# A change to a kernel

A Trainium2 kernel in raw Bass. Each change is traced through the code before it is run; then its result is given, and at the end why.

## The inputs

From the reference program:

~~~python
D_MODEL = 1024
BATCH = 1
SEQ = 256
DEPTH = 2
GRID_W = 64
CTX_LEN = 256
EPS = 1e-6
N_MOD = 6
HEAD_DIM = 64
N_Q_HEADS = 8
N_KV_HEADS = 2
Q_PER_KV = N_Q_HEADS // N_KV_HEADS
WINDOW = 128
ATTN_BLOCK = 128
BAND = 3 * ATTN_BLOCK
ROPE_BASE = 10000.0
FNET_GROUPS = 4
FNET_GROUP_DIM = 128
FNET_WIDTH = FNET_GROUPS * FNET_GROUP_DIM
HYENA_WIDTH = 512
HYENA_ORDER = 2
SHORT_CONV = 3
FILTER_EMB = 33
FILTER_BANDS = (FILTER_EMB - 1) // 2
FILTER_HIDDEN = 64
DECAY_TARGET = 1e-2
FAST_DECAY_PCT = 0.3
SLOW_DECAY_PCT = 1.5
ATTN_WIDTH = N_Q_HEADS * HEAD_DIM
KV_WIDTH = N_KV_HEADS * HEAD_DIM
N_BRANCHES = 3
Q_OFF = 0
K_OFF = Q_OFF + ATTN_WIDTH
V_OFF = K_OFF + KV_WIDTH
F_OFF = V_OFF + KV_WIDTH
H_OFF = F_OFF + FNET_WIDTH
G_OFF = H_OFF + (HYENA_ORDER + 1) * HYENA_WIDTH
IN_WIDTH = G_OFF + N_BRANCHES * D_MODEL
N_EXPERTS = 16
N_GROUPS = 4
EXPERTS_PER_GROUP = N_EXPERTS // N_GROUPS
TOP_K = 2
EXPERT_FF = 1024
EXPERT_BLOCK = 128
~~~

The reference program's inputs, by name, type and shape:

~~~text
x: float32 [1, 256, 1024]
c: float32 [1, 1024]
ctx: float32 [1, 256, 1024]
c_ctx: float32 [1024]
w_mod: float32 [2, 1024, 6144]
b_mod: float32 [2, 6144]
norm_mix: float32 [2, 1024]
norm_ffn: float32 [2, 1024]
w_in: float32 [2, 1024, 5888]
attn_sink: float32 [2, 8]
conv_w: float32 [2, 3, 1536]
conv_b: float32 [2, 1536]
filt_w1: float32 [2, 33, 64]
filt_b1: float32 [2, 64]
filt_freq: float32 [2, 64]
filt_w2: float32 [2, 64, 64]
filt_b2: float32 [2, 64]
filt_w3: float32 [2, 64, 2048]
hyena_bias: float32 [2, 2, 512]
w_branch_attn: float32 [2, 512, 1024]
w_branch_fnet: float32 [2, 512, 1024]
w_branch_hyena: float32 [2, 512, 1024]
w_out: float32 [2, 1024, 1024]
w_router: float32 [1024, 16]
b_router: float32 [16]
w_exp_gate: float32 [2, 16, 1024, 1024]
w_exp_up: float32 [2, 16, 1024, 1024]
w_exp_down: float32 [2, 16, 1024, 1024]
norm_final: float32 [1024]
~~~

## The kernel

This version passes the check below. Parts that the changes do not touch are left out, as marked.

~~~python
from contextlib import ExitStack
import concourse.bass as bass
from concourse import mybir
F32 = mybir.dt.float32
F32R = mybir.dt.float32r
I32 = mybir.dt.int32
ALU = mybir.AluOpType
ACT = mybir.ActivationFunctionType
AX = mybir.AxisListType
P = 128
D = 1024
KB = D // P
SEQ = 256
DEPTH = 2
HD = 64
# ... lines 16 to 20 left out
CH = 512
SLOT = KB * CH
HALF = SLOT // 2
N_RAW, N_SPLIT = 6, 3
PER_EXPERT = 12
PER_LAYER = PER_EXPERT * NE
# ... lines 27 to 38 left out
C_EXP = C_MASK + 2 * 512
C_END = C_EXP + 64
# ... lines 41 to 45 left out
    S = list(range(len(T) // 2))
# ... lines 47 to 50 left out
        for half in range(2):
# ... lines 52 to 99 left out
        for half in range(2):
# ... lines 101 to 105 left out
        for half in range(2):
            job("act", "hT", l, 1, tb, half)
    for tb in T:
        job("act", "r", l, tb)
    job("dve", "cnt", l)
    return out
def filter_jobs(l, g):
# ... lines 113 to 124 stand in the diff
        jobs += [(n, "dve") for n in ([(kind, l, i)] if kind == "mod" else filter_jobs(l, i))]
    for l in range(DEPTH):
        jobs += plan_jobs(l)
    order = [n for n, _ in jobs]
    taker = dict(jobs)
    DONE = {n: i + 1 for i, n in enumerate(order)}
    TAKEN, seen = {}, {"act": 0, "dve": 0}
    for n in order:
        seen[taker[n]] += 1
        TAKEN[n] = seen[taker[n]]
# ... lines 135 to 137 left out
    mix = []
# ... lines 139 to 142 left out
    layer_start = []
    for l in range(DEPTH):
        layer_start.append(len(mix))
        last = tokens_of(l)[-1]
        for c in ("v", "x1", "x2", "q", "kv", "f"):
            mix.append((("in", l, c), w_in(l, c, 0, 256 if c == "kv" else CH), ("in", l, c, 3 if c == "kv" else last)))
        for br, (g, wb) in enumerate((("ga", "w_branch_attn"), ("gf", "w_branch_fnet"), ("gh", "w_branch_hyena"))):
            mix.append((("g", l, br, 0), w_in(l, g, 0, CH), ("g", l, br, 0, last)))
            mix.append((("g", l, br, 1), w_in(l, g, 1, CH), ("g", l, br, 1, last)))
            mix.append((("b", l, br), A[wb][l].rearrange("(k p) n -> p k n", p=P), ("b", l, br, 1, last)))
        for n in range(2):
            mix.append((("o", l, n), A["w_out"][l, :, n * CH:(n + 1) * CH].rearrange("(k p) n -> p k n", p=P),
                        ("o", l, n, last)))
    slot_at, loads, base_loads, n_mix = {}, [0] * N_RAW, [], 0
# ... lines 157 to 169 stand in the diff
        def sb(name, shape, dt=F32):
            return ctx.enter_context(nc.sbuf_tensor(name, shape, dt))
        def sem(name):
            return ctx.enter_context(nc.semaphore(name))
        bank = [ctx.enter_context(nc.psum_tensor(f"bank{i}", [P, 512], F32)) for i in range(8)]
        ring_at = -(-nc.sbuf_base // 32) * 32
        ring = sb("ring", [P, 6 * SLOT])
# ... lines 177 to 184 left out
        const = sb("const", [P, C_END])
# ... lines 186 to 197 left out
        filt = lent(0, 2048).rearrange("p (d t n) -> p d t n", d=2, t=2)
        filt_pm = lent(2048, 2048).rearrange("p (d t n) -> p d t n", d=2, t=2)
        filt_abs = lent(4096, 2048).rearrange("p (d t n) -> p d t n", d=2, t=2)
# ... lines 201 to 206 left out
        hid = lent(11264, 1024).rearrange("p (i n) -> p i n", i=4)
# ... lines 208 to 219 left out
        A_bc = work[:, 0:2048].rearrange("p (s n) -> p s n", s=2)
        B_bc = work[:, 2048:4096].rearrange("p (s n) -> p s n", s=2)
# ... lines 222 to 226 left out
        PT = work[:, 2048:3072].rearrange("p (i k n) -> p i k n", i=2, k=4)
# ... lines 228 to 252 left out
        def parts(name, shape, at):
            return nc.alloc_sbuf_tensor_at(name, shape, F32R, offset=at)
# ... lines 255 to 259 left out
        xsT_lo = parts("xsT_lo", [P, 2, KB, P], work_at)
        final_w = mixed[:, 2048:3072]
        final_rows = mixed[:, 0:2048].rearrange("p (i n) -> p i n", i=2)
        m_hi = parts("m_hi", [P, 4, 2 * CH], ring_at + 4 * 2 * SLOT)
        m_lo = parts("m_lo", [P, 2 * SLOT], ring_at)
# ... lines 265 to 272 stand in the diff
        fcol = sb("fcol", [64, DEPTH, 3])
        stat = sb("stat", [P, 5, 4])
        att = sb("att", [P, 2, 6, NH])
        rt = mixed[:, 6144:7168].rearrange("p (i n) -> p i n", i=16)
        rt4 = sb("rt4", [P, 8, 16])
        rt1 = sb("rt1", [P, 8, 4])
        w_tok = sb("w_tok", [P, 2, 4])
        idx_tok = sb("idx_tok", [P, 2, 4], I32)
        tok_id = sb("tok_id", [P, 4], I32)
        idx_exp = sb("idx_exp", [P, NE], I32)
        idx_over = sb("idx_over", [P, 1], I32)
        zero_i = work[:, 7680:7680 + ROWS_PER_PART].bitcast(I32)
        most = sb("most", [P, 1], I32)
        pace = c_raw[:, 0, :]
        idx_beyond = c_act[:, 0:4, :].rearrange("p k s -> p (k s)").rearrange("p (i t) -> p i t", i=2).bitcast(I32)
        spec_dram = nc.dram_tensor("spec_dram", (DEPTH, P, 2 * 5 * HY), F32, kind="Internal").ap()
        x_dram = nc.dram_tensor("x_dram", (P * 2, D), F32, kind="Internal").ap()
        mod_dram = nc.dram_tensor("mod_dram", (DEPTH, 2, 6, D), F32, kind="Internal").ap()
        hp_dram = nc.dram_tensor("hp_dram", (DEPTH * 2, SEQ + 2, 3 * HY), F32, kind="Internal").ap()
        ys_dram = nc.dram_tensor("ys_dram", (P * NE, D), F32, kind="Internal").ap()
        ys_over = [nc.dram_tensor(f"ys_over{l}", (P * NE * OVER_BLOCKS[l], D), F32, kind="Internal").ap()
                   for l in range(DEPTH)]
        h2_of = [nc.dram_tensor(f"h2_dram{l}", (P * len(tokens_of(l)), D), F32, kind="Internal").ap() for l in range(DEPTH)]
        row_tok_of = [nc.dram_tensor(f"row_tok{l}", (P * ROWS_PER_PART, 1), I32, kind="Internal").ap()
                      for l in range(DEPTH)]
# ... lines 298 to 304 stand in the diff
        dve_step = sem("dve_step")
        act_step = sem("act_step")
        mod_stored = sem("mod_stored")
        zero_ready = sem("zero_ready")
        zero_stored = sem("zero_stored")
        ab_loaded = sem("ab_loaded")
# ... lines 311 to 317 left out
        sin_in = sem("sin_in")
        spec_stored = sem("spec_stored")
        spec_loaded = sem("spec_loaded")
        x_loaded = sem("x_loaded")
        x_stored = sem("x_stored")
        split_hi = sem("split_hi")
        split_lo = sem("split_lo")
        split_used = sem("split_used")
        hT_high = sem("hT_high")
        mT_high = sem("mT_high")
        sin_out = sem("sin_out")
        abs_ready = sem("abs_ready")
# ... lines 330 to 352 left out
        lo_done = sem("lo_done")
# ... lines 354 to 366 left out
        out_stored = sem("out_stored")
        over = [{n: sem(f"over{l}_{n}") for n in ("w", "idx", "xs", "xt", "xe", "gu", "s", "h", "ht", "he", "d", "ys",
                                                  "st", "got", "pace")} for l in range(DEPTH)]
        ctx.enter_context(nc.allow_non_contiguous_dma(reason="small vectors laid along the partitions"))
# ... lines 371 to 377 stand in the diff
                return w[l, e, :, n * CH:(n + 1) * CH].rearrange("(k p) n -> p k n", p=P)
            return w[l, bass.ds(e, 1), :, n * CH:(n + 1) * CH].rearrange("o (k p) n -> p (o k) n", p=P)
        def slot(s, cols=CH):
            return ring[:, s * SLOT:s * SLOT + KB * cols].rearrange("p (k n) -> p k n", k=KB)
# ... lines 382 to 386 left out
        def quarter(key, q):
            cols = 256 if key[0] == "in" and key[2] == "kv" else CH
            at = slot_at[key][0] * SLOT + q * 2 * cols
            return slice(at, at + 2 * cols), 2 * cols
# ... lines 391 to 400 left out
        def position(e, p):
            if isinstance(e, int) and e == 0:
                return p
            return (p + 2 - (8 if isinstance(e, int) and e == NE else 0)) % N_RAW
        def turns(e):
# ... lines 406 to 416 stand in the diff
                for b in range(2):
# ... lines 418 to 423 stand in the diff
                    .then_inc(convw_loaded, 16)
                for tb in T:
                    if i >= 2:
                        sp.wait_ge(conv_done, i - 1)
# ... lines 428 to 431 left out
                    i += 1
            n = 0
            for l in range(DEPTH):
                until = layer_start[l + 1] if l + 1 < DEPTH else len(mix)
# ... lines 436 to 455 stand in the diff
                        sp.wait_ge(lo_done, ready_at(e, p) + (l * PER_LAYER - N_RAW))
                    sp.dma_start(raw(i), quarter_w(l, EXPERT_W[p // 4], e if p < 8 else e - 1, p % 4))\
                        .then_inc(slot_loaded[i], 16)
                def turn(e):
                    for p in range(turns(e)):
                        load(e, p)
                turn(0)
                turn(1)
                with sp.Fori(2, NE) as e:
# ... lines 465 to 472 stand in the diff
                with sp.If(busiest > P):
                    sp.wait_ge(w_used, (l + 1) * PER_LAYER)
                    def load_all(e, done):
                        if done is not None:
                            sp.wait_ge(o["d"], done)
                        for c, (name, half) in enumerate(EXPERT_CHUNKS):
                            sp.dma_start(slot(c), expert_w(l, name, e, half)).then_inc(o["w"], 16)
# ... lines 480 to 486 left out
                    sp.wait_ge(o["d"], NE * OVER_BLOCKS[l])
            sp.wait_ge(final_ready, 1)
            sp.dma_start(out[0, 0:P, :], final_rows[:, 0, :]).then_inc(out_stored, 16)
            sp.wait_ge(final_ready, 2)
            sp.dma_start(out[0, P:2 * P, :], final_rows[:, 1, :]).then_inc(out_stored, 16)
# ... lines 492 to 500 stand in the diff
                (norm_rows[:, :, 1, :], A["norm_ffn"].partition_broadcast(2)),
                (wr[:, :, :], A["w_router"].rearrange("(k p) e -> p k e", p=P)),
                (br_bc[:, :], A["b_router"].partition_broadcast(P)),
                (sink[:, :, :], A["attn_sink"].partition_broadcast(P)),
                (tok_id[:, :], A["k_tok"]),
                (fcol[:, :, 0], A["filt_b1"].rearrange("l h -> h l")),
            ]
            for dst, src in small:
                pool.dma_start(dst, src).then_inc(small_loaded, 16)
            pool.dma_start(fcol[:, :, 1], A["filt_freq"].rearrange("l h -> h l")).then_inc(filt_loaded, 16)
            pool.dma_start(fcol[:, :, 2], A["filt_b2"].rearrange("l h -> h l")).then_inc(filt_loaded, 16)
# ... lines 512 to 519 left out
            for l in range(DEPTH):
                if l > 0:
                    pool.wait_ge(dve_took, TAKEN[("f3", l - 1, 1, 1, 1)])
                for dst, src in ((w1, A["filt_w1"][l]), (w2, A["filt_w2"][l]), (w3, A["filt_w3"][l]),
                                 (feats, A["k_feats"]), (decay, A["k_decay"].rearrange("p (i n) -> p i n", i=3))):
                    pool.dma_start(dst, src).then_inc(filt_loaded, 16)
                for o in range(2):
# ... lines 527 to 544 stand in the diff
                pool.wait_ge(mm_done, DONE[("fy", l, len(T) // 2 - 1, 3)])
                pool.dma_start(hy_bias, A["hyena_bias"][l].partition_broadcast(P)).then_inc(bias_loaded, 16)
                pool.wait_ge(y_ready, 2 * (T_BEFORE[l] + len(T)))
                pool.dma_start(G_bc, rows_of(l, 2)).then_inc(g_loaded, 16)
                pool.wait_ge(mm_done, DONE[("c", l, 1, len(T) // 2 - 1, 1)])
                pool.dma_start(B_bc, rows_of(l, 3)).then_inc(ab_loaded, 16)
                pool.dma_start(A_bc, rows_of(l, 4)).then_inc(ab_loaded, 16)
                pool.wait_ge(mm_done, DONE[("g", l, 2, 1, T[-1])])
                x_src = A["x"][0] if l == 0 else x_dram
                pool.dma_start(x[:, 0:2, :], x_src.rearrange("(t p) n -> p t n", p=P)).then_inc(x_loaded, 16)
                if len(T) > 2:
                    pool.dma_start(x[:, 2:4, :], A["ctx"][0].rearrange("(t p) n -> p t n", p=P)).then_inc(x_loaded, 16)
                pool.wait_ge(dve_took, TAKEN[("o", l, 1, T[-1])])
                pool.dma_start(G_bc, rows_of(l, 5)).then_inc(g_loaded, 16)
# ... lines 559 to 590 left out
                with pool.If(busiest > P):
                    nc.gpsimd.tensor_tensor(pace, pace, pace, ALU.subtract).then_inc(o["pace"], 1)
                    with pool.Fori(0, OVER_BLOCKS[l]) as b:
                        with pool.Fori(0, NE) as e:
# ... lines 595 to 597 left out
                            pool.wait_ge(o["pace"], k * 2 + 1)
                            nc.gpsimd.tensor_tensor(pace, pace, pace, ALU.subtract).then_inc(o["pace"], 1)
# ... lines 600 to 603 left out
                            pool.wait_ge(o["pace"], k * 2 + 2)
                            nc.gpsimd.tensor_tensor(pace, pace, pace, ALU.subtract).then_inc(o["pace"], 1)
# ... lines 606 to 608 left out
                    pool.wait_ge(o["pace"], 2 * m_over + 1)
# ... lines 610 to 622 left out
                nc.gpsimd.tensor_tensor(pace, pace, pace, ALU.subtract).then_inc(got_ready, 1)
# ... lines 624 to 629 left out
            pool.dma_start(final_w, A["norm_final"].partition_broadcast(P)).then_inc(final_loaded, 16)
            pool.wait_ge(final_loaded, 16)
        @block.scalar
        def _(act):
            took = [0]
            def take(name):
                assert taker[name] == "act" and TAKEN[name] == took[0] + 1, name
# ... lines 637 to 655 stand in the diff
            def split_high(key):
# ... lines 657 to 664 stand in the diff
                            act.wait_ge(mm_done, DONE[SPLIT[c - 1][1]])
                    cols, n = quarter(key, q)
                    nc.scalar.activation(m_hi[:, q, 0:n], ring[:, cols], ACT.Copy).then_inc(split_hi, 1)
                    yield
            def high_parts(l, tb, half, name, out_sem):
                act.wait_ge(mm_done, DONE[name])
                b = bank[(DONE[name] - 1) % 8]
                nc.scalar.activation(hT_hi[:, 4 * half:4 * half + 4, tb * P:(tb + 1) * P],
                                     b[:, :].rearrange("p (k n) -> p k n", k=4), ACT.Copy).then_inc(out_sem, 1)
            def transposed(l, ph, tbs):
                for tb in tbs:
                    for half in range(2):
                        b = take(("hT", l, ph, tb, half))
# ... lines 678 to 691 stand in the diff
                i = 3 * T_BEFORE[l]
                for c, name in enumerate(("v", "x1", "x2")):
                    ahead = split_high(("in", l, ("x1", "x2", "q")[c]))
                    for _ in range(3):
                        next(ahead)
                    for k, tb in enumerate(T):
# ... lines 698 to 702 left out
                        nc.scalar.activation(hstage[:, i % 2, :], b[:, :], ACT.Copy).then_inc(act_took, 1)
# ... lines 704 to 711 left out
                ahead = split_high(("g", l, 0, 0))
                for _ in range(3):
                    next(ahead)
                for k, tb in enumerate(T):
# ... lines 716 to 718 left out
                    nc.scalar.activation(frow[:, tb, :], b[:, :], ACT.Copy).then_inc(act_took, 1)
                for tb in range(4):
                    b = take(("kT", l, tb))
                    nc.scalar.activation(kT[:, tb * P:(tb + 1) * P], b[:, 0:P], ACT.Copy).then_inc(act_took, 1)
                for tb in T:
                    b = take(("qT", l, tb))
                    nc.scalar.activation(qT[:, :, tb * P:(tb + 1) * P], b[:, :].rearrange("p (j n) -> p j n", j=4),
                                         ACT.Copy).then_inc(act_took, 1)
                for s in range(len(T) // 2):
                    for g in range(5):
                        if g < 4:
                            b = take(("fp", l, s, g))
                            nc.scalar.activation(pq[:, g % 2, :], b[:, :], ACT.Copy).then_inc(act_took, 1)
# ... lines 732 to 737 left out
                for i in range(len(heads) + 3):
                    if i < len(heads):
# ... lines 740 to 742 left out
                        if i >= 2:
                            act.wait_ge(mm_done, DONE[("pt", l, *heads[i - 2])])
# ... lines 745 to 873 left out
                if l + 1 < DEPTH:
                    act.wait_ge(lo_done, (l + 1) * PER_LAYER)
# ... lines 876 to 879 left out
        def _(dve):
            steps = [0]
            took = [0]
            def link(ins):
                steps[0] += 1
                ins.then_inc(dve_step, 1)
                dve.wait_ge(dve_step, steps[0])
            def take(name):
                assert taker[name] == "dve" and TAKEN[name] == took[0] + 1, name
                took[0] += 1
                dve.wait_ge(mm_done, DONE[name])
# ... lines 891 to 897 stand in the diff
                TT(row, take_row[0:2, :], row, ALU.add).then_inc(dve_took, 1)
                dve.wait_ge(dve_took, took[0])
                if c in (2, 3, 8, 9):
                    link(nc.vector.scalar_tensor_tensor(out=row, in0=row, scalar=1.0,
                                                        in1=norm_rows[:, l, c // 6, (c % 2) * CH:(c % 2 + 1) * CH],
                                                        op0=ALU.add, op1=ALU.mult))
            def hidden_layer(l, n):
# ... lines 905 to 916 left out
                nc.vector.tensor_scalar(h0, h0, PI, -PI, ALU.min, ALU.max).then_inc(sin_in, 1)
                dve.wait_ge(sin_out, 2 * l + n + 1)
            def taps(l, o):
                if o or l:
                    dve.wait_ge(abs_ready, 8 * l + 4 * o)
                    dve.wait_ge(mm_done, DONE[("fk", l - 1 + o, 1 - o, 4)])
# ... lines 923 to 928 left out
                for tt in range(2):
                    link(TT(filt_pm[:, 0, tt, :], filt[:, 0, tt, :], filt[:, 1, tt, :], ALU.add))
                    ins = TT(filt_pm[:, 1, tt, :], filt[:, 0, tt, :], filt[:, 1, tt, :], ALU.subtract)
                    link(ins) if tt == 0 else ins.then_inc(pm_ready, 1)
# ... lines 933 to 944 left out
            def filter_step(l, g):
                if g < 2:
                    hidden_layer(l, g)
                elif g == 2:
                    taps(l, 0)
                elif g in (3, 5):
                    tap_norm(l, g // 4)
                elif g == 4:
                    tap_spectra(l, 0)
# ... lines 954 to 961 stand in the diff
                    link(nc.vector.tensor_tensor_reduce(hrow[:, k % 2, :], x[:, tb, :], x[:, tb, :], 1.0, 0.0,
                                                        ALU.mult, ALU.add, stat[:, 0, k:k + 1]))
                nc.vector.tensor_scalar(stat[:, 1, 0:nt], stat[:, 0, 0:nt], 1.0 / D, EPS, ALU.mult, ALU.add)\
                    .then_inc(var_ready, 1)
                dve.wait_ge(root_ready, ph + 1)
                link(nc.vector.reciprocal(stat[:, 3, 0:nt], stat[:, 2, 0:nt]))
                link(TT(stat[:, 4, 0:nt], stat[:, 3, 0:nt], stat[:, 3, 0:nt], ALU.mult))
                link(TT(stat[:, 4, 0:nt], stat[:, 4, 0:nt], stat[:, 1, 0:nt], ALU.mult))
                link(nc.vector.tensor_scalar(stat[:, 4, 0:nt], stat[:, 4, 0:nt], -0.5, 1.5, ALU.mult, ALU.add))
                link(TT(stat[:, 3, 0:nt], stat[:, 3, 0:nt], stat[:, 4, 0:nt], ALU.mult))
            def split_low(key):
                for q in range(4):
                    dve.wait_ge(split_hi, 4 * SPLIT_NO[key] + q + 1)
# ... lines 975 to 980 stand in the diff
                TT(lo[:, tb, 4 * half:4 * half + 4, :], b[:, :].rearrange("p (k n) -> p k n", k=4),
                   hT_hi[:, 4 * half:4 * half + 4, tb * P:(tb + 1) * P].bitcast(F32), ALU.subtract).then_inc(dve_took, 1)
            def low_rows(l, tb):
                if l and tb < 2:
                    dve.wait_ge(x_stored, 16 * (tb + 1))
                for half in range(2):
# ... lines 987 to 993 stand in the diff
                        dve.wait_ge(mm_done, DONE[("hT", l, p, tbs[k - 2], 1)])
                        if p == 1:
                            dve.wait_ge(h2_stored[k % 2], 16 * (T_BEFORE[l] // 2 + k // 2))
                    link(nc.vector.scalar_tensor_tensor(out=hrow[:, k % 2, :], in0=x[:, tb, :], scalar=stat[:, 3, k:k + 1],
                                                        in1=A_bc[:, tb // 2, :], op0=ALU.mult, op1=ALU.mult))
                    TT(hrow[:, k % 2, :], hrow[:, k % 2, :], B_bc[:, tb // 2, :], ALU.add).then_inc(rows_ready, 1)
# ... lines 1000 to 1004 left out
            def rotate(src, tb, nh, j, dst):
# ... lines 1006 to 1011 left out
                TT(t0, src.rearrange("p (h d) -> p h d", h=nh), cos, ALU.mult).then_inc(dve_step, 1)
# ... lines 1013 to 1017 left out
                if nh == NH:
                    a = rope_tmp[:, 0, :].rearrange("p (g j d) -> p g j d", g=2, j=4)
                    b2 = rope_tmp[:, 1, :].rearrange("p (g j d) -> p g j d", g=2, j=4)
# ... lines 1021 to 1029 stand in the diff
                def convolve(c, key):
                    i = 3 * T_BEFORE[l] + c * nt
                    low = split_low(key)
                    dve.wait_ge(convw_loaded, 32 * (3 * l + c + 1))
# ... lines 1034 to 1053 left out
                for k, tb in enumerate(T):
                    b = take(("in", l, "q", tb))
                    if k == 0:
                        dve.wait_ge(mm_done, DONE[("hT", l, 0, 3, 1)])
# ... lines 1058 to 1149 left out
                for br in range(3):
                    for _ in split_low(("g", l, br, 1)):
                        pass
                    for n in range(2):
# ... lines 1154 to 1156 left out
                        for tb in T:
# ... lines 1158 to 1168 left out
                            ins = TT(m, m, merge_tmp, ALU.add)
# ... lines 1170 to 1290 left out
                def low_of(bk, hi, lo, half, par, made, out_sem, v):
                    dve.wait_ge(made, v)
                    part = slice(4 * half, 4 * half + 4)
# ... lines 1294 to 1362 left out
        def _(pe):
            at = [0]
            def begin(*name):
                i = at[0]
                assert order[i] == name, (order[i], name)
                if i >= 8:
                    old = order[i - 8]
                    pe.wait_ge(act_took if taker[old] == "act" else dve_took, TAKEN[old])
                at[0] += 1
                return bank[i % 8]
            def mm(o, a, b, first, last):
# ... lines 1374 to 1393 stand in the diff
                    for tt in range(2):
                        b = begin("f3", l, o, d, tt)
                        mm(b[:, :], hid[0:64, 3, tt * P:(tt + 1) * P],
                           w3[:, (2 * o + d) * HY:(2 * o + d + 1) * HY], True, True).then_inc(mm_done, 1)
            def tap_norm(l, o):
                pe.wait_ge(abs_ready, 8 * l + 4 * o + 4)
                b = begin("fn", l, o)
                for i in range(4):
                    ins = mm(b[:, :], ones, filt_abs[:, i // 2, i % 2, :], i == 0, i == 3)
                ins.then_inc(mm_done, 1)
            def tap_spectra(l, o):
                pe.wait_ge(pm_ready, 2 * l + o + 1)
                for k, (blk, sign) in enumerate(((FR0, 0), (FR1, 0), (FIZ, 1), (FI1, 1), (FRN, 0))):
                    b = begin("fk", l, o, k)
                    for tt in range(2):
                        ins = mm(b[:, :], dft[:, tt, blk, :], filt_pm[:, sign, tt, :], tt == 0, tt == 1)
                    ins.then_inc(mm_done, 1)
            def filter_step(l, g):
                if g == 0:
                    pe.wait_ge(filt_loaded, 16 * (7 + 5 * l))
                    b = begin("fl", l, 1)
                    mm(b[0:64, 0:SEQ], w1, feats, True, True).then_inc(mm_done, 1)
                elif g == 1:
                    pe.wait_ge(sin_out, 2 * l + 1)
                    b = begin("fl", l, 2)
                    mm(b[0:64, 0:SEQ], w2, hid[0:64, 2, :], True, True).then_inc(mm_done, 1)
# ... lines 1420 to 1425 stand in the diff
                    taps(l, 1)
                else:
# ... lines 1428 to 1433 stand in the diff
                Lb = NE * l
                def turn_rows(p, tbs):
                    for k, tb in enumerate(tbs):
                        pe.wait_ge(rows_ready, ROWS_AT[l, p] + k + 1)
# ... lines 1438 to 1440 left out
                def part_products(b, lo, tb, key, q, last):
                    cols, n = quarter(key, q)
                    c = n // 2
                    for k in range(2):
                        kk = 2 * q + k
                        th, tl = hT_hi[:, kk, tb * P:(tb + 1) * P], lo[:, tb, kk, :]
                        wh = m_hi[:, q, k * c:(k + 1) * c]
# ... lines 1448 to 1450 left out
                        ins = mm(b[:, 0:c], tl, wh, False, kk == KB - 1)
                    if q == 3:
                        ins.then_inc(mm_done, 1)
                    elif last:
                        ins.then_inc(split_used, 1)
                def project(key, names, tbs, lo=hT_lo, ready=None):
                    n0 = 4 * SPLIT_NO[key]
                    if ready is None:
                        banks = [begin(*n) for n in names]
                        for q in range(4):
                            pe.wait_ge(split_lo, n0 + q + 1)
# ... lines 1462 to 1464 left out
                    for name, tb in zip(names, tbs):
                        pe.wait_ge(dve_took, TAKEN[ready(tb)])
                        b = begin(*name)
                        for q in range(4):
                            pe.wait_ge(split_lo, n0 + q + 1)
                            part_products(b, lo, tb, key, q, tb == tbs[-1])
                turn_rows(0, range(4))
                for c in ("v", "x1", "x2", "q", "kv", "f"):
                    tbs = range(4) if c == "kv" else T
                    if c == "x1":
                        pe.wait_ge(dve_took, TAKEN[("hT", l, 0, 3, 1)])
                    project(("in", l, c), [("in", l, c, tb) for tb in tbs], tbs,
                            ready=(lambda tb: ("hT", l, 0, tb, 1)) if c == "v" else None)
                for tb in range(4):
                    pe.wait_ge(dve_took, TAKEN[("in", l, "kv", tb)])
                    b = begin("kT", l, tb)
                    turn(b, krow[:, tb, :], 1).then_inc(mm_done, 1)
                for tb in T:
                    pe.wait_ge(dve_took, TAKEN[("in", l, "q", tb)])
# ... lines 1484 to 1487 left out
                for s in range(nt // 2):
                    for g in range(5):
                        if g < 4:
                            b = begin("fp", l, s, g)
                            for tt in range(2):
                                ins = mm(b[:, :], frow[:, 2 * s + tt, g * P:(g + 1) * P],
                                         four[:, tt * 512:(tt + 1) * 512], tt == 0, tt == 1)
                            ins.then_inc(mm_done, 1)
                        if g > 0:
                            pe.wait_ge(act_took, TAKEN[("fp", l, s, g - 1)])
                            b = begin("fy", l, s, g - 1)
                            for j in range(2):
                                ins = mm(b[:, 0:SEQ], four[:, 1024 + j * P:1024 + (j + 1) * P],
# ... lines 1501 to 1509 left out
                for i in range(len(heads) + 3):
# ... lines 1511 to 1522 left out
                    if i >= 3:
# ... lines 1524 to 1528 left out
                        for n, k in enumerate(kb):
                            ins = mm(b[:, 0:HD], PT[:, (i - 3) % 2, n, :], vrow[:, k, g * HD:(g + 1) * HD], n == 0,
# ... lines 1531 to 1536 left out
                for o in range(2):
                    for s in range(nt // 2):
                        if o:
                            pe.wait_ge(y_ready, 2 * T_BEFORE[l] + 2 * (s + 1))
                        for blk in (FR0, FI0, FR1, FI1):
                            b = begin("u", l, o, s, blk)
                            for tt in range(2):
                                ins = mm(b[:, :], dft[:, tt, blk, :], z[:, 2 * s + tt, 0, :], tt == 0, tt == 1)
                            ins.then_inc(mm_done, 1)
                    for s in range(nt // 2):
                        pe.wait_ge(spec_ready, 2 * T_BEFORE[l] + 2 * (o * (nt // 2) + s + 1))
                        for tt in range(2):
                            b = begin("c", l, o, s, tt)
                            for k in range(4):
                                ins = mm(b[:, :], inv[:, k, tt * P:(tt + 1) * P], Yspec[:, s, k, :], k == 0, k == 3)
# ... lines 1552 to 1557 left out
                for br in range(3):
# ... lines 1559 to 1562 left out
                    for n in range(2):
                        for tb in T:
                            b = begin("b", l, br, n, tb)
                            for k in range(4):
                                ins = mm(b[:, :], branch_T[br][:, k, tb * P:(tb + 1) * P], wb[:, k, n * CH:(n + 1) * CH],
# ... lines 1568 to 1578 left out
                for tb in T:
                    pe.wait_ge(act_took, TAKEN[("hT", l, 1, tb, 1)])
                    b = begin("r", l, tb)
                    for k in range(KB):
                        ins = mm(b[:, 0:NE], hT[:, k, tb * P:(tb + 1) * P], wr[:, k, :], k == 0, k == KB - 1)
# ... lines 1584 to 1590 left out
                for k in range(nt):
                    ins = mm(b[:, 64:64 + NE], ones, sel[:, k, :], k == 0, k == nt - 1)
# ... lines 1593 to 1605 left out
                def turn_rows_of(dst, src):
                    s4 = src.rearrange("p (q i k) -> p q k i", q=2, k=2)
                    for j in range(4):
                        ins = nc.tensor.transpose(dst[:, j * P:(j + 1) * P], s4[:, j // 2, j % 2, :], ident)
                    return ins
                def product(bk, hi, lo, e, p, par):
                    pe.wait_ge(lo_done, ready_at(e, p) + Wb)
                    i = position(e, p) % N_SPLIT
                    for k in range(2):
                        kk = 2 * (p % 4) + k
# ... lines 1616 to 1620 left out
                        for n in range(2):
                            cols = slice(k * D + n * CH, k * D + (n + 1) * CH)
                            ins = mm(bk[n][:, :], lo[:, par, kk, :], w_hi[:, i, cols], False, p % 4 == 3 and k == 1)
# ... lines 1624 to 1690 left out
def _constants():
# ... lines 1692 to 1695 left out
    const = np.zeros((128, C_END), f32)
# ... lines 1697 to 1720 left out
    for half, pos in ((0, t // 64), (1, t % 64)):
# ... lines 1722 to 1730 left out
    const[:, C_EXP:C_END] = np.tile(np.arange(16), 4)[None]
# ... lines 1732 to 1739 left out
    tt = pos / f32(255)
# ... lines 1741 to 1770 left out
~~~

## The check

Each version is built for the chip and then run in the instruction-level simulator with its race detector on. The run must end, and the outputs must be finite and agree with the reference within bounds. A version can fail by a data race, a semaphore race, a deadlock, NaN or inf, wrong values, a read of memory that it has not written, or a refusal by the build. The simulator fills memory that was never written with NaN and refuses most reads of bytes that still belong to an earlier tile. The race detector takes semaphore waits and drains, with what follows from them, as order. Queue order serves between TensorE's matmuls and transposes, except in the row-tile case below; on another engine it does not order a compute instruction's write after an earlier compute instruction's read, whatever the distance. It also counts as data races, when nothing orders them, two engines on one PSUM bank and 32-partition quadrant, reads included; two matmuls from different row tiles of one tiling mode into one bank and quadrant; and two Pool instructions in which different Q7 cores both read or both write the same 16 partitions, the cores being counted from each operand's start partition. A wait on an engine's compute instruction covers its earlier compute instructions. Most reads of SBUF or PSUM bytes last written under another tensor's name are refused, padding included.

## Change 1, to the kernel above

~~~diff
--- before.py
+++ after.py
@@ -113,12 +113,13 @@
     taps = [[("f3", l, o, d, tt) for d in range(2) for tt in range(2)] for o in range(2)]
     spec = [[("fk", l, o, b) for b in range(5)] for o in range(2)]
     return [[("fl", l, 1)], [("fl", l, 2)], taps[0], [("fn", l, 0)], spec[0] + taps[1], [("fn", l, 1)], spec[1]][g]
+FILTER_AFTER = [1, 2, 3, 5, 6, 8, 9]
 OPENING = []
 for _l in range(DEPTH):
     for _c in range(12):
         OPENING.append(("mod", _l, _c))
-        if 1 <= _c <= 7:
-            OPENING.append(("filter", _l, _c - 1))
+        if _c in FILTER_AFTER:
+            OPENING.append(("filter", _l, FILTER_AFTER.index(_c)))
 def hybrid_kernel(nc, A, out):
     jobs = []
     for kind, l, i in OPENING:
@@ -157,13 +158,14 @@
     for l in range(DEPTH):
         until = layer_start[l + 1] if l + 1 < DEPTH else len(mix)
         for key, _, _ in mix[n_mix:until]:
-            s = n_mix % 3 if key[0] == "mod" else (n_mix - layer_start[l]) % 2
+            s = n_mix % 2 if key[0] == "mod" else (n_mix - layer_start[l]) % 2
             loads[2 * s] += 1
+            loads[2 * s + 1] += 1
             slot_at[key] = (s, 16 * loads[2 * s])
             n_mix += 1
         base_loads.append(list(loads))
         loads = [x + PER_LAYER // N_RAW for x in loads]
-    SPLIT = [(key, last) for key, _, last in mix if key[0] in ("in", "g", "o")]
+    SPLIT = [(key, last) for key, _, last in mix if key[0] in ("mod", "in", "g", "o")]
     SPLIT_NO = {key: i for i, (key, _) in enumerate(SPLIT)}
     ctx = ExitStack()
     with ctx:
@@ -265,8 +267,12 @@
         hT_hi = parts("hT_hi", [P, KB, 512], hT_at)
         hT_lo = parts("hT_lo", [P, 4, KB, P], x_at)
         mT_lo = parts("mT_lo", [P, 4, KB, P], ring_at + 4 * M)
+        c_raw_at = -(-nc.sbuf_base // 32) * 32
         c_raw = sb("c_raw", [P, KB, 2])
+        c_act_at = -(-nc.sbuf_base // 32) * 32
         c_act = sb("c_act", [P, KB, 2])
+        c_hi = parts("c_hi", [P, KB, 2], c_raw_at)
+        c_lo = parts("c_lo", [P, KB, 2], c_act_at)
         wr = sb("wr", [P, KB, NE])
         br_bc = sb("br_bc", [P, NE])
         sink = sb("sink", [P, DEPTH, NH])
@@ -298,7 +304,9 @@
         slot_loaded = [sem(f"slot_loaded{i}") for i in range(6)]
         const_loaded = sem("const_loaded")
         small_loaded = sem("small_loaded")
+        c_loaded = sem("c_loaded")
         c_ready = sem("c_ready")
+        c_low = sem("c_low")
         mm_done = sem("mm_done")
         act_took = sem("act_took")
         dve_took = sem("dve_took")
@@ -371,7 +379,7 @@
         block = ctx.enter_context(nc.Block())
         T_BEFORE = [0, 4]
         ROWS_AT = {(0, 0): 0, (0, 1): 4, (1, 0): 8, (1, 1): 12}
-        N_SMALL = 16 * 11
+        N_SMALL = 16 * 9
         def expert_w(l, name, e, n):
             w = A[name]
             if isinstance(e, int):
@@ -406,11 +414,10 @@
             return 8 if isinstance(e, int) and e == 0 else PER_EXPERT
         @block.sync
         def _(sp):
-            sp.dma_start(const[:, :], A["k_const"]).then_inc(const_loaded, 16)
-            owner = [None] * 3
-            def wait_slot(s):
-                if owner[s] is not None:
-                    sp.wait_ge(owner[s][0], owner[s][1])
+            owner = [None] * N_RAW
+            def wait_place(i):
+                if owner[i] is not None:
+                    sp.wait_ge(owner[i][0], owner[i][1])
             def conv_loads(l, c):
                 T = tokens_of(l)
                 i = 3 * T_BEFORE[l] + c * len(T)
@@ -418,6 +425,8 @@
                     sp.wait_ge(hp_stored[b], 16 * (i + len(T)) // 2)
                 if c > 0:
                     sp.wait_ge(conv_done, i)
+                elif l == 0:
+                    sp.wait_ge(mod_stored, 16 * DEPTH)
                 sp.dma_start(conv_w[:, 0:3, :], A["conv_w"][l, :, c * HY:(c + 1) * HY].partition_broadcast(P))\
                     .then_inc(convw_loaded, 16)
                 sp.dma_start(conv_w[:, 3, :], A["conv_b"][l, c * HY:(c + 1) * HY].partition_broadcast(P))\
@@ -436,20 +445,27 @@
                 while n < until:
                     key, src, last = mix[n]
                     s = slot_at[key][0]
-                    wait_slot(s)
                     if key[0] == "b":
                         dst = ring[:, s * SLOT:(s + 1) * SLOT].rearrange("p (k n) -> p k n", k=4)
                     else:
                         dst = slot(s, src.shape[-1])
-                    sp.dma_start(dst, src).then_inc(slot_loaded[2 * s], 16)
-                    owner[s] = (mm_done, DONE[last])
+                    k2 = src.shape[1] // 2
+                    for half in range(2):
+                        wait_place(2 * s + half)
+                        part = slice(half * k2, (half + 1) * k2)
+                        sp.dma_start(dst[:, part, :], src[:, part, :]).then_inc(slot_loaded[2 * s + half], 16)
+                        owner[2 * s + half] = (mm_done, DONE[last])
+                    if key in SPLIT_NO:
+                        owner[2 * s] = (split_used, 3 * SPLIT_NO[key] + 2)
+                    if n == 1:
+                        sp.dma_start(const[:, :], A["k_const"]).then_inc(const_loaded, 16)
                     n += 1
                     if key[0] == "in" and key[2] in ("x2", "q", "kv"):
                         conv_loads(key[1], ("x2", "q", "kv").index(key[2]))
                 def load(e, p):
                     i = position(e, p) % N_RAW
                     if isinstance(e, int) and e == 0 and p < N_RAW:
-                        wait_slot(i // 2)
+                        wait_place(i)
                         if i // 2 == 2:
                             sp.wait_ge(mm_done, DONE[("o", l, 1, tokens_of(l)[-1])])
                     else:
@@ -465,8 +481,8 @@
                     turn(e)
                 for p in range(8, PER_EXPERT):
                     load(NE, p)
-                for s in range(3):
-                    owner[s] = (lo_done, (l + 1) * PER_LAYER - N_RAW + 2 * s + 2)
+                for i in range(N_RAW):
+                    owner[i] = (lo_done, (l + 1) * PER_LAYER - N_RAW + i + 1)
                 o = over[l]
                 sp.wait_ge(idx_ready, 2 * l + 2)
                 busiest = sp.value_load(most[0:1, 0:1], min_val=0, max_val=512)
@@ -492,9 +508,9 @@
             sp.wait_ge(out_stored, 32)
         @block.gpsimd
         def _(pool):
+            def rows_of(l, j):
+                return mod_dram[l, :, j, :].partition_broadcast(P)
             small = [
-                (c_raw[:, :, 0], A["c"].rearrange("o (k p) -> p (o k)", p=P)),
-                (c_raw[:, :, 1], A["c_ctx"].rearrange("(k p) -> p k", p=P)),
                 (mod_rows[0], A["b_mod"][0].partition_broadcast(2)),
                 (mod_rows[1], A["b_mod"][1].partition_broadcast(2)),
                 (norm_rows[:, :, 0, :], A["norm_mix"].partition_broadcast(2)),
@@ -527,18 +543,21 @@
                     pool.wait_ge(dve_took, TAKEN[("fk", l, o, 4)])
                     pool.dma_start(spec_dram[l, :, o * 5 * HY:(o + 1) * 5 * HY],
                                    spectra[:, o, :, :].rearrange("p b n -> p (b n)")).then_inc(spec_stored, 16)
+                if l == DEPTH - 1:
+                    pool.dma_start(x[:, 0:2, :], A["x"][0].rearrange("(t p) n -> p t n", p=P)).then_inc(x_loaded, 16)
+                    pool.dma_start(x[:, 2:4, :], A["ctx"][0].rearrange("(t p) n -> p t n", p=P)).then_inc(x_loaded, 16)
                 pool.wait_ge(dve_took, TAKEN[("mod", l, 11)])
                 pool.dma_start(mod_dram[l].rearrange("s j n -> s (j n)"), mod_rows[l]).then_inc(mod_stored, 16)
                 pool.wait_ge(mod_stored, 16 * (l + 1))
-            pool.dma_start(x[:, 0:2, :], A["x"][0].rearrange("(t p) n -> p t n", p=P)).then_inc(x_loaded, 16)
-            pool.dma_start(x[:, 2:4, :], A["ctx"][0].rearrange("(t p) n -> p t n", p=P)).then_inc(x_loaded, 16)
-            def rows_of(l, j):
-                return mod_dram[l, :, j, :].partition_broadcast(P)
+                if l == 0:
+                    pool.dma_start(B_bc, rows_of(0, 0)).then_inc(ab_loaded, 16)
+                    pool.dma_start(A_bc, rows_of(0, 1)).then_inc(ab_loaded, 16)
             for l in range(DEPTH):
                 T = tokens_of(l)
                 Lb = NE * l
-                pool.dma_start(B_bc, rows_of(l, 0)).then_inc(ab_loaded, 16)
-                pool.dma_start(A_bc, rows_of(l, 1)).then_inc(ab_loaded, 16)
+                if l > 0:
+                    pool.dma_start(B_bc, rows_of(l, 0)).then_inc(ab_loaded, 16)
+                    pool.dma_start(A_bc, rows_of(l, 1)).then_inc(ab_loaded, 16)
                 pool.wait_ge(conv_done, 3 * (T_BEFORE[l] + len(T)))
                 pool.dma_start(four, A["k_four"]).then_inc(four_loaded, 16)
                 pool.dma_start(spectra.rearrange("p o b n -> p (o b n)"), spec_dram[l]).then_inc(spec_loaded, 16)
@@ -637,19 +656,12 @@
                 took[0] += 1
                 act.wait_ge(mm_done, DONE[name])
                 return bank[(DONE[name] - 1) % 8]
-            act.wait_ge(small_loaded, N_SMALL)
+            act.dma_start(c_raw[:, :, 0], A["c"].rearrange("o (k p) -> p (o k)", p=P)).then_inc(c_loaded, 16)
+            act.dma_start(c_raw[:, :, 1], A["c_ctx"].rearrange("(k p) -> p k", p=P)).then_inc(c_loaded, 16)
+            act.wait_ge(c_loaded, 32)
             nc.scalar.activation(c_act[:, :, :], c_raw[:, :, :], ACT.Silu).then_inc(c_ready, 1)
-            for l in range(DEPTH):
-                for n in range(2):
-                    act.wait_ge(sin_in, 2 * l + n + 1)
-                    nc.scalar.activation(hid[0:64, 2 + n, :], hid[0:64, 0, :], ACT.Sin).then_inc(sin_out, 1)
-                for o in range(2):
-                    if o:
-                        act.wait_ge(mm_done, DONE[("fn", l, 0)])
-                    for d in range(2):
-                        for tt in range(2):
-                            act.wait_ge(dve_took, TAKEN[("f3", l, o, d, tt)])
-                            nc.scalar.activation(filt_abs[:, d, tt, :], filt[:, d, tt, :], ACT.Abs).then_inc(abs_ready, 1)
+            act.wait_ge(c_ready, 1)
+            nc.scalar.activation(c_hi[:, :, :], c_act[:, :, :], ACT.Copy).then_inc(c_ready, 1)
             def root(ph, nt):
                 act.wait_ge(var_ready, ph + 1)
                 nc.scalar.activation(stat[:, 2, 0:nt], stat[:, 1, 0:nt], ACT.Sqrt).then_inc(root_ready, 1)
@@ -657,8 +669,8 @@
                 c = SPLIT_NO[key]
                 s, v = slot_at[key]
                 for q in range(4):
-                    act.wait_ge(slot_loaded[2 * s], v)
-                    if c and SPLIT[c - 1][0][1] == key[1]:
+                    act.wait_ge(slot_loaded[2 * s + q // 2], v)
+                    if c:
                         if q < 3:
                             act.wait_ge(split_used, 3 * (c - 1) + q + 1)
                         else:
@@ -678,14 +690,35 @@
                         nc.scalar.activation(hT[:, 4 * half:4 * half + 4, tb * P:(tb + 1) * P],
                                              b[:, :].rearrange("p (k n) -> p k n", k=4), ACT.Copy)\
                             .then_inc(act_took, 1)
+            def filter_step(l, g):
+                if g < 2:
+                    act.wait_ge(sin_in, 2 * l + g + 1)
+                    nc.scalar.activation(hid[0:64, 2 + g, :], hid[0:64, 0, :], ACT.Sin).then_inc(sin_out, 1)
+                if g in (2, 4):
+                    o = g // 4
+                    if o:
+                        act.wait_ge(mm_done, DONE[("fn", l, 0)])
+                    for d in range(2):
+                        for tt in range(2):
+                            act.wait_ge(dve_took, TAKEN[("f3", l, o, d, tt)])
+                            nc.scalar.activation(filt_abs[:, d, tt, :], filt[:, d, tt, :], ACT.Abs).then_inc(abs_ready, 1)
+            for _ in split_high(("mod", 0, 0)):
+                pass
+            for kind, l, i in OPENING:
+                if kind == "filter":
+                    filter_step(l, i)
+                elif (l, i) == (DEPTH - 1, 11):
+                    root(0, 4)
+                    for _ in split_high(("in", 0, "v")):
+                        pass
+                else:
+                    for _ in split_high(("mod", l, i + 1) if i < 11 else ("mod", l + 1, 0)):
+                        pass
             for l in range(DEPTH):
                 T = tokens_of(l)
                 Lb = NE * l
-                if l == 0:
-                    act.wait_ge(mm_done, DONE[("mod", DEPTH - 1, 11)])
-                    for _ in split_high(("in", l, "v")):
-                        pass
-                root(2 * l, 4)
+                if l:
+                    root(2 * l, 4)
                 for tb in range(4):
                     for half in range(2):
                         high_parts(l, tb, half, ("hT", l, 0, tb, half), hT_high)
@@ -891,7 +924,8 @@
                 return bank[(DONE[name] - 1) % 8]
             def TT(o, a, b, op):
                 return nc.vector.tensor_tensor(o, a, b, op)
-            dve.wait_ge(small_loaded, N_SMALL)
+            dve.wait_ge(c_ready, 2)
+            TT(c_lo[:, :, :], c_act[:, :, :], c_hi[:, :, :].bitcast(F32), ALU.subtract).then_inc(c_low, 1)
             def modulation(l, c):
                 take_row = take(("mod", l, c))
                 row = mod_rows[l][:, c * CH:(c + 1) * CH]
@@ -954,8 +988,6 @@
                     taps(l, 1)
                 else:
                     tap_spectra(l, 1)
-            for kind, l, i in OPENING:
-                modulation(l, i) if kind == "mod" else filter_step(l, i)
             def inverse_rms(ph, tbs):
                 nt = len(tbs)
                 for k, tb in enumerate(tbs):
@@ -975,6 +1007,22 @@
                     cols, n = quarter(key, q)
                     TT(m_lo[:, cols], ring[:, cols], m_hi[:, q, 0:n].bitcast(F32), ALU.subtract).then_inc(split_lo, 1)
                     yield
+            for _ in split_low(("mod", 0, 0)):
+                pass
+            dve.wait_ge(small_loaded, N_SMALL)
+            for kind, l, i in OPENING:
+                if kind == "filter":
+                    filter_step(l, i)
+                    continue
+                if (l, i) == (DEPTH - 1, 11):
+                    dve.wait_ge(x_loaded, 32)
+                    inverse_rms(0, range(4))
+                    ahead = ("in", 0, "v")
+                else:
+                    ahead = ("mod", l, i + 1) if i < 11 else ("mod", l + 1, 0)
+                for _ in split_low(ahead):
+                    pass
+                modulation(l, i)
             def low_parts(l, tb, half, name, lo, in_sem, v):
                 b = take(name)
                 dve.wait_ge(in_sem, v)
@@ -987,7 +1035,8 @@
                     low_parts(l, tb, half, ("hT", l, 0, tb, half), hT_lo, hT_high, 8 * l + 2 * tb + half + 1)
             def norm(l, p, tbs):
                 ph = 2 * l + p
-                inverse_rms(ph, tbs)
+                if ph:
+                    inverse_rms(ph, tbs)
                 dve.wait_ge(ab_loaded, 32 * (ph + 1))
                 for k, tb in enumerate(tbs):
                     if k >= 2:
@@ -1021,9 +1070,6 @@
                     return TT(dst.rearrange("p (j g d) -> p g j d", g=2, j=4), a, b2, ALU.add)
                 return TT(dst, rope_tmp[:, 0, 0:w], rope_tmp[:, 1, 0:w], ALU.add)
             dve.wait_ge(const_loaded, 16)
-            for _ in split_low(("in", 0, "v")):
-                pass
-            dve.wait_ge(x_loaded, 32)
             for l in range(DEPTH):
                 T = tokens_of(l)
                 nt = len(T)
@@ -1374,20 +1420,30 @@
                 return nc.tensor.matmul(o, a, b, start=first, stop=last)
             def wait_chunk(key):
                 s, v = slot_at[key]
-                pe.wait_ge(slot_loaded[2 * s], v)
+                for half in range(2):
+                    pe.wait_ge(slot_loaded[2 * s + half], v)
                 return s
             def turn(dst, src, n):
                 for j in range(n):
                     ins = nc.tensor.transpose(dst[:, j * P:(j + 1) * P], src[:, j * P:(j + 1) * P], ident)
                 return ins
-            pe.wait_ge(const_loaded, 16)
-            pe.wait_ge(c_ready, 1)
+            pe.wait_ge(c_low, 1)
             def modulation(l, c):
-                w = slot(wait_chunk(("mod", l, c)))
-                b = begin("mod", l, c)
-                for k in range(KB):
-                    ins = mm(b[0:2, :], c_act[:, k, :], w[:, k, :], k == 0, k == KB - 1)
-                ins.then_inc(mm_done, 1)
+                key = ("mod", l, c)
+                b = begin(*key)
+                for q in range(4):
+                    pe.wait_ge(split_lo, 4 * SPLIT_NO[key] + q + 1)
+                    at, _ = quarter(key, q)
+                    for k in range(2):
+                        kk = 2 * q + k
+                        wh = m_hi[:, q, k * CH:(k + 1) * CH]
+                        mm(b[0:2, :], c_hi[:, kk, :], wh, kk == 0, False)
+                        mm(b[0:2, :], c_hi[:, kk, :], m_lo[:, at.start + k * CH:at.start + (k + 1) * CH], False, False)
+                        ins = mm(b[0:2, :], c_lo[:, kk, :], wh, False, kk == KB - 1)
+                    if q < 3:
+                        ins.then_inc(split_used, 1)
+                    else:
+                        ins.then_inc(mm_done, 1)
             def taps(l, o):
                 pe.wait_ge(sin_out, 2 * l + 2)
                 for d in range(2):
@@ -1420,6 +1476,8 @@
                 elif g == 2:
                     taps(l, 0)
                 elif g in (3, 5):
+                    if l == 0 and g == 3:
+                        pe.wait_ge(const_loaded, 16)
                     tap_norm(l, g // 4)
                 elif g == 4:
                     tap_spectra(l, 0)
@@ -1428,6 +1486,7 @@
                     tap_spectra(l, 1)
             for kind, l, i in OPENING:
                 modulation(l, i) if kind == "mod" else filter_step(l, i)
+            pe.wait_ge(small_loaded, N_SMALL)
             for l in range(DEPTH):
                 T = tokens_of(l)
                 nt = len(T)
~~~

### Trace

1. Hunks in order.
 - Filter steps move to after mod chunks 1, 2, 3, 5, 6, 8, 9.
 - mod weights use two slots, count both halves in `loads`, and join `SPLIT`.
 - `c_hi` is placed at `c_raw_at` and `c_lo` at `c_act_at`.
 - New semaphores are `c_loaded` and `c_low`; `N_SMALL` becomes 16*9.
 - SP: `wait_place` per half slot, a `mod_stored` wait before the first conv load, and const loaded after chunk 1.
 - Pool: the c loads leave `small`; x and layer 0's `A_bc`/`B_bc` load earlier.
 - ACT: loads c, writes `c_act` and `c_hi`, and interleaves splits with filter steps.
 - DVE: writes `c_lo`, interleaves `split_low` with `modulation`, and runs `inverse_rms(0)` inside the opening.
 - PE: three products per k block for mod; the const wait moves and a small wait is added.

2. Is `N_SMALL` right? The list now holds two `mod_rows`, two `norm_rows`, `wr`, `br_bc`, `sink`, `tok_id` and `fcol`: 9 entries, 144. It matches. The DVE waits for it before the first `modulation`, and PE before the layers.

3. Do slots and semaphore values agree? With 24 mod chunks, n=0 goes to slot 0, n=1 to slot 1, n=23 to slot 1. `layer_start[0]` is 24, so ("in",0,"v") goes to slot 0. Each use adds 16 to both halves, and `slot_at` stores one value that serves both. `split_high` waits on `slot_loaded[2*s + q // 2]`: q 0,1 for the first half, 2,3 for the second. For n=2, SP waits `split_used` >= 2 for half 0 (quarters 0 and 1 of chunk 0 consumed) and `mm_done` for half 1. `m_hi` starts at byte 8*SLOT, which is slot 2, and spans 4*1024 = 4096 floats, one slot; no mod chunk loads there now. `wait_chunk` for "b" waits for both halves, and its four k rows split two and two. These agree.

4. Can the opening deadlock? First trip: ACT splits mod 0, the DVE makes its low parts, PE multiplies. ACT's split of mod 1 quarter q<3 waits for `split_used` >= q+1, which PE gives in mod 0; quarter 3 waits for mod 0's `mm_done`. The DVE runs `split_low` of mod 1 before `modulation(0, 0)`, and PE waits on a bank only eight jobs back. Middle trip, after mod 1: ACT has split mod 2 and waits `sin_in` >= 1; the DVE has lowered mod 2, taken mod 1 and enters `filter_step(0, 0)`; PE issues "fl". All three agree on the order. Last trip, (1, 11): the DVE waits `x_loaded` 32, which Pool issues after the take of ("fk",1,1,4); that filter step follows mod 9, so it is already past. The DVE gives `var_ready` and ACT answers in `root(0, 4)`; then both split ("in",0,"v"), whose slot 0 was used by chunk 22. No cycle.

5. Does the added `mod_stored` wait on SP stall? It comes after the load of ("in",0,"x2"), while the store needs only the take of (1, 11), whose weights and the v chunk are already loaded. It passes.

6. Are the mod products legal and rightly grouped? For kk=0 the first product has start True; only the last product at kk=7 has stop. Stationary is `c_hi[:, kk, :]`, [128, 2]; moving is 512 columns; output is `b[0:2, :]`, one bank. `m_lo` at `at.start` lies in the slot being consumed. PE waits for each quarter's `split_lo`, which follows `split_hi`. The sum hi*hi + hi*lo + lo*hi is a sound split.

7. Is const ready when read? PE's `tap_norm` uses `ones` and waits `const_loaded` at l=0, g=3. The filter's first two steps use `w1`, `feats`, `w2` and `hid`; taps use `w3`. The DVE's const wait comes after the opening, while `taps` and `tap_norm` on DVE are partly left out. SP issues const after n=1 without depending on the others.

8. Do the earlier loads of x and `A_bc`/`B_bc` overwrite live filter buffers? `A_bc` and `B_bc` are `work[:, 0:4096]`, their loads issued before layer 1's filter loads. The definition of `lent` stands among the lines left out, so whether it reaches `work` or x cannot be settled here. Nothing printed shows an overlap, but a possible race remains.

9. Who writes the bytes of `c_raw` and `c_act` now? ACT's DMAs write `c_raw`, `c_loaded` 32 is awaited, and Silu reads it. After `c_ready` 1, `activation(c_hi[:, :, :], c_act[:, :, :], ACT.Copy)` writes all 16 floats per partition under the name `c_hi`, at the address of `c_raw`. Then the DVE writes `c_lo` over `c_act`. PE's reads use the new names, after `c_low`. Within the opening every read uses the name last written.

10. Does anything read `c_raw` or `c_act` later under the old name? `idx_beyond` views `c_act` and holds indices, so it has to be filled before use; its writer is left out. `pace = c_raw[:, 0, :]` also remains, and Pool runs `nc.gpsimd.tensor_tensor(pace, pace, pace, ALU.subtract).then_inc(got_ready, 1)` at the layer loop's own indentation, outside `pool.If(busiest > P)`. Both inputs are `pace`, so it reads `c_raw` before it writes it.

11. Does something write `pace` under its own name between? Before the change, the c loads were the last writers, under `c_raw`, so the read was good. Now the last writer is ACT's `c_hi` Copy. Every printed Pool instruction on `pace` reads it as well as writing it; none is a plain fill. Lines 559 to 590 and 610 to 622 are left out and a fill there cannot be excluded, but none is printed, and the diff adds none. The check refuses most reads of bytes last written under another tensor's name, so layer 0's first executed `pace` subtraction likely stops the run. The values would be finite, and subtracting them from themselves harmless; the refusal goes by ownership.

12. Weighing: the opening's handshakes, halves and counts close. The possible race of step 8 would be met earlier but depends on unseen placement. The `pace` read in step 10 is met on every schedule in layer 0, through the aliasing of `c_hi` on `c_raw`. The forecast is a refused read of memory that holds another tensor's data.

Verdict before the run: it reads memory that it has not written, or goes out of bounds (chance of passing: 14 in 100).

### Result

The version failed with a data race.

~~~text
RaceCondition: Single-core race (core 0)
WRITE(ring) without proper synchronization with prior op READ(ring) which is Activation instruction #172, but this WRITE is only synchronized with Activation instructions through #171. The current op is SDMA packets on HWDGE queue of SP (qSPDynamicHW) engines 0,1,2,3,4,5,6,7,8,9,10,11,12,13,14,15 (#103 on engine 0).
Prior Instruction I-1827 : ACT Activation wait:S[split_used]>=84 out=[dt.float32r@m_hi_55_set+2048:[[4096, 128], [1, 512]]] in=[dt.float32@ring_set+1024:[[24576, 128], [1, 512]], 0, 1, 0] func=ActivationFunctionType.Copy  update:S[split_hi]++1
Current Instruction I-244 :  SP DMACopy wait:S[split_used]>=86 out=[dt.float32@ring_set:[[24576, 128], [512, 4], [1, 512]]] in=[dt.float32@in_w_in_dram_set+2816:[[5888, 128], [753664, 4], [1, 512]]] queue=qSPDynamicHW mode=Copy oob_is_err=True cce_op=AluOpType.bypass single_packet=False ant_dge_precooked=True  update:S[slot_loaded0]+=16
~~~

## Trying a fix

The SP copy at column 2816 is `("g", 0, 0, 0)`, entering slot 0 after `("in", 0, "kv")`. Its wait, `split_used` >= 86, is 3*28+2: only kv quarters 0 and 1 consumed. The prior ACT copy reads `ring` at 1024, which is kv quarter 2, itself gated at 84 = 3*27+3. `quarter` gives kv 256 columns, so all four quarters fill elements 0 to 2047, one place. The new `owner[2 * s] = (split_used, ...)` line assumes two quarters per place, which step 3 accepted. A repair must keep kv's first place until `mm_done`; the narrow width identifies it. Reuse of bytes also fails step 11's `pace`: `c_hi` renamed them. A Pool fill after the last mod take restores `c_raw`.

~~~diff
--- before.py
+++ after.py
@@ -456,5 +456,5 @@
                         sp.dma_start(dst[:, part, :], src[:, part, :]).then_inc(slot_loaded[2 * s + half], 16)
                         owner[2 * s + half] = (mm_done, DONE[last])
-                    if key in SPLIT_NO:
+                    if key in SPLIT_NO and src.shape[-1] == CH:
                         owner[2 * s] = (split_used, 3 * SPLIT_NO[key] + 2)
                     if n == 1:
@@ -553,4 +553,7 @@
                     pool.dma_start(B_bc, rows_of(0, 0)).then_inc(ab_loaded, 16)
                     pool.dma_start(A_bc, rows_of(0, 1)).then_inc(ab_loaded, 16)
+                if l == DEPTH - 1:
+                    nc.gpsimd.memset(pace, 0.0).then_inc(c_low, 1)
+                    pool.wait_ge(c_low, 2)
             for l in range(DEPTH):
                 T = tokens_of(l)
~~~

Chunk g waits for kv's last `mm_done`, after every split and product of kv; the kernel before the change waited there too, so no cycle is expected. The other split chunks keep the early release. The fill follows the last mod products through `dve_took`, and its `c_low` increment comes after PE's wait. The remaining risk is a fault later in the run, in the expert phase or in left-out writers of `idx_beyond`; a pass seems likely. Chance of passing: 77 in 100.

The patched version passed the check.

The run confirms that the ring race is gone; a chip was not tried. The width test cures the fault and gives up only the early release of kv's first place, which holds all of kv. "Reuse of bytes also fails step 11's `pace`" is stated as fact, but no run showed that refusal and a fill in the lines left out could prevent it: a guess. The memset was not tested alone, so its need is not proven. If it is needed, it answers only the check's rule on tensor names: without it the subtractions would read the finite values of `c_hi`, as step 11 said.

## Why change 1 failed

The check takes semaphore waits as order, so `wait_place` must cover every earlier read and write of the bytes that the half-slot DMA overwrites; the writes count because `m_lo` lies on the ring. Before the change `owner[s] = (mm_done, DONE[last])` did so at any width. On a chip nothing orders that DMA after the reads either; the Trainium skill's architecture page calls unsynchronised access to the same memory a real hazard. Whether timing would let it strike was not run.

The trace in hindsight. Step 3 went wrong. Its conclusion "These agree" accepted the release of a first half after two quarters for every chunk, although only a 512-column mod chunk had been computed. Its words on `slot_loaded`, "q 0,1 for the first half, 2,3 for the second", hold for kv too, whose DMA is divided by k rows; the early reuse of the bytes does not. `ring[:, s * SLOT:s * SLOT + KB * cols]`, with kv's 256 columns, showed it. Step 12 said that halves and counts close only for the opening, whose chunks are all 512 wide; no step weighed kv.

Steps 10 to 12 forecast the `pace` read as the failure, though step 11 granted that a fill in the lines left out could not be excluded. The failing run stopped on the race and showed nothing of it. The patched version fills `pace` under the name `c_raw` before the layers, so its pass does not settle whether the read would have been refused; that remains likely. The race left open in step 8 was not reported in the patched version's run either, which keeps those early loads as the change made them.

To carry over. When a wait for a whole slot is split into waits for its halves, compute each chunk's byte range for every width the slot carries, the narrowest included, and match the early release to all earlier reads and writes of the overwritten range.
